# Vector engine order around the two feed-forward entries: weight residuals, token residuals and the overflow flag

A Trainium2 kernel in raw Bass, reviewed for correctness before it was run.

## The reference

~~~python
import jax, jax.numpy as jnp
from jax import lax
import numpy as np
D_MODEL = 1024
BATCH = 1
SEQ = 256
DEPTH = 2
CHUNK = 64
Q_BLOCK = 128
CONV_WIDTH = 1024
CONV_GROUPS = 16
CONV_K = 3
MLA_HEADS = 16
QK_NOPE = 64
QK_ROPE = 32
V_DIM = 64
Q_LORA = 256
KV_LORA = 128
ROPE_THETA = 10000.0
N_BRANCH = 2
D_FF_DENSE = 2816
N_EXPERTS = 8
TOP_K = 2
D_FF_EXPERT = 1792
N_DENSE = (DEPTH + 1) // 2
N_MOE = DEPTH // 2
EPS = 1e-6
IN_SIZES = (CONV_WIDTH, CONV_WIDTH, CONV_WIDTH, Q_LORA, KV_LORA + QK_ROPE, N_BRANCH * D_MODEL)
IN_COLS = sum(IN_SIZES)
kernel_name = "hybrid_shortconv_mla_moe_trunk"
def rmsnorm(x, g):
    xf = x.astype(jnp.float32)
    inv = lax.rsqrt(jnp.mean(xf * xf, axis=-1, keepdims=True) + EPS)
    return (xf * inv).astype(x.dtype) * g
def rope_tables(positions):
    inv_freq = ROPE_THETA ** (-jnp.arange(0, QK_ROPE, 2, dtype=jnp.float32) / QK_ROPE)
    ang = positions.astype(jnp.float32)[..., None] * inv_freq
    return jnp.cos(ang), jnp.sin(ang)
def apply_rope(t, cos, sin):
    t1, t2 = jnp.split(t, 2, axis=-1)
    cos = cos.astype(t.dtype)
    sin = sin.astype(t.dtype)
    return jnp.concatenate([t1 * cos - t2 * sin, t1 * sin + t2 * cos], axis=-1)
def short_conv_mixer(gate_b, gate_c, u, conv_w, w_out):
    z = gate_c * u
    z = lax.conv_general_dilated(
        z, conv_w.astype(z.dtype), window_strides=(1,), padding=[(CONV_K - 1, 0)],
        dimension_numbers=("NWC", "WIO", "NWC"), feature_group_count=CONV_WIDTH)
    return (gate_b * z) @ w_out
def chunk_causal_attention(q_nope, q_rope, k_nope, k_rope, v):
    B, S, H, _ = q_nope.shape
    n_blk = S // Q_BLOCK
    scale = (QK_NOPE + QK_ROPE) ** -0.5
    k_chunk = jnp.arange(S) // CHUNK
    def to_blocks(t):
        return jnp.moveaxis(t.reshape((B, n_blk, Q_BLOCK) + t.shape[2:]), 1, 0)
    def one_block(args):
        blk, qn, qr = args
        s = (jnp.einsum("bqhd,bkhd->bhqk", qn, k_nope).astype(jnp.float32)
             + jnp.einsum("bqhr,bkr->bhqk", qr, k_rope).astype(jnp.float32)) * scale
        q_chunk = (blk * Q_BLOCK + jnp.arange(Q_BLOCK)) // CHUNK
        mask = k_chunk[None, :] <= q_chunk[:, None]
        s = jnp.where(mask[None, None], s, -jnp.inf)
        p = jax.nn.softmax(s, axis=-1).astype(v.dtype)
        return jnp.einsum("bhqk,bkhd->bqhd", p, v)
    o = lax.map(one_block, (jnp.arange(n_blk), to_blocks(q_nope), to_blocks(q_rope)))
    return jnp.moveaxis(o, 0, 1).reshape(B, S, H, V_DIM)
def mla_mixer(c_q, c_kv_full, cos, sin, g_q, g_kv, w_uq, w_ukv, w_o):
    B, S, _ = c_q.shape
    c_q = rmsnorm(c_q, g_q)
    q = (c_q @ w_uq).reshape(B, S, MLA_HEADS, QK_NOPE + QK_ROPE)
    q_nope = q[..., :QK_NOPE]
    q_rope = apply_rope(q[..., QK_NOPE:], cos[:, :, None, :], sin[:, :, None, :])
    c_kv = rmsnorm(c_kv_full[..., :KV_LORA], g_kv)
    k_rope = apply_rope(c_kv_full[..., KV_LORA:], cos, sin)
    kv = (c_kv @ w_ukv).reshape(B, S, MLA_HEADS, QK_NOPE + V_DIM)
    k_nope = kv[..., :QK_NOPE]
    v = kv[..., QK_NOPE:]
    o = chunk_causal_attention(q_nope, q_rope, k_nope, k_rope, v)
    return o.reshape(B, S, MLA_HEADS * V_DIM) @ w_o
def swiglu(t, w_gate, w_up, w_down):
    return (jax.nn.silu(t @ w_gate) * (t @ w_up)) @ w_down
def moe_swiglu(x, w_router, w_gate, w_up, w_down):
    B, S, D = x.shape
    t = x.reshape(B * S, D)
    logits = (t @ w_router).astype(jnp.float32)
    top_vals, top_idx = lax.top_k(logits, TOP_K)
    top_w = jax.nn.softmax(top_vals, axis=-1)
    gates = jnp.sum(jax.nn.one_hot(top_idx, N_EXPERTS, dtype=jnp.float32) * top_w[..., None], axis=1)
    out = jnp.zeros_like(t)
    for e in range(N_EXPERTS):
        out = out + gates[:, e:e + 1].astype(t.dtype) * swiglu(t, w_gate[e], w_up[e], w_down[e])
    return out.reshape(B, S, D)
def setup_inputs(seed: int = 0) -> dict:
    key = jax.random.key(seed)
    ks = jax.random.split(key, 32)
    def nrm(k, shape, fan_in):
        return jax.random.normal(k, shape, jnp.float32) * (fan_in ** -0.5)
    def gain(k, shape):
        return 1.0 + 0.05 * jax.random.normal(k, shape, jnp.float32)
    x = jax.random.normal(ks[0], (BATCH, SEQ, D_MODEL), jnp.float32)
    offset = jax.random.randint(ks[1], (BATCH,), 0, 64, dtype=jnp.int32) * CHUNK
    positions = offset[:, None] + jnp.arange(SEQ, dtype=jnp.int32)[None, :]
    H = MLA_HEADS
    return {
        "x": x,
        "positions": positions,
        "norm_mix": gain(ks[2], (DEPTH, D_MODEL)),
        "w_in": nrm(ks[3], (DEPTH, D_MODEL, IN_COLS), D_MODEL),
        "b_gate": 0.02 * jax.random.normal(ks[4], (DEPTH, N_BRANCH * D_MODEL), jnp.float32),
        "conv_w": nrm(ks[5], (DEPTH, CONV_K, 1, CONV_WIDTH), CONV_K),
        "w_conv_out": nrm(ks[6], (DEPTH, CONV_WIDTH, D_MODEL), CONV_WIDTH),
        "norm_q": gain(ks[7], (DEPTH, Q_LORA)),
        "norm_kv": gain(ks[8], (DEPTH, KV_LORA)),
        "w_uq": nrm(ks[9], (DEPTH, Q_LORA, H * (QK_NOPE + QK_ROPE)), Q_LORA),
        "w_ukv": nrm(ks[10], (DEPTH, KV_LORA, H * (QK_NOPE + V_DIM)), KV_LORA),
        "w_attn_out": nrm(ks[11], (DEPTH, H * V_DIM, D_MODEL), H * V_DIM),
        "w_mix_out": nrm(ks[12], (DEPTH, D_MODEL, D_MODEL), D_MODEL),
        "norm_ffn": gain(ks[13], (DEPTH, D_MODEL)),
        "dense_w_gate": nrm(ks[14], (N_DENSE, D_MODEL, D_FF_DENSE), D_MODEL),
        "dense_w_up": nrm(ks[15], (N_DENSE, D_MODEL, D_FF_DENSE), D_MODEL),
        "dense_w_down": nrm(ks[16], (N_DENSE, D_FF_DENSE, D_MODEL), D_FF_DENSE),
        "router_w": nrm(ks[17], (N_MOE, D_MODEL, N_EXPERTS), D_MODEL),
        "moe_w_gate": nrm(ks[18], (N_MOE, N_EXPERTS, D_MODEL, D_FF_EXPERT), D_MODEL),
        "moe_w_up": nrm(ks[19], (N_MOE, N_EXPERTS, D_MODEL, D_FF_EXPERT), D_MODEL),
        "moe_w_down": nrm(ks[20], (N_MOE, N_EXPERTS, D_FF_EXPERT, D_MODEL), D_FF_EXPERT),
        "norm_final": gain(ks[21], (D_MODEL,)),
    }
def reference(x, positions, norm_mix, w_in, b_gate, conv_w, w_conv_out, norm_q, norm_kv,
              w_uq, w_ukv, w_attn_out, w_mix_out, norm_ffn, dense_w_gate, dense_w_up,
              dense_w_down, router_w, moe_w_gate, moe_w_up, moe_w_down, norm_final):
    cos, sin = rope_tables(positions)
    split_at = [int(v) for v in np.cumsum(IN_SIZES)[:-1]]
    h = x
    for layer in range(DEPTH):
        xn = rmsnorm(h, norm_mix[layer])
        proj = xn @ w_in[layer]
        gate_b, gate_c, u, c_q, c_kv_full, gate_logits = jnp.split(proj, split_at, axis=-1)
        y_a = short_conv_mixer(gate_b, gate_c, u, conv_w[layer], w_conv_out[layer])
        y_b = mla_mixer(c_q, c_kv_full, cos, sin, norm_q[layer], norm_kv[layer],
                        w_uq[layer], w_ukv[layer], w_attn_out[layer])
        g_a, g_b = jnp.split(jax.nn.sigmoid(gate_logits + b_gate[layer]), N_BRANCH, axis=-1)
        h = h + (g_a * y_a + g_b * y_b) @ w_mix_out[layer]
        xn = rmsnorm(h, norm_ffn[layer])
        i = layer // 2
        if layer % 2 == 0:
            f = swiglu(xn, dense_w_gate[i], dense_w_up[i], dense_w_down[i])
        else:
            f = moe_swiglu(xn, router_w[i], moe_w_gate[i], moe_w_up[i], moe_w_down[i])
        h = h + f
    return rmsnorm(h, norm_final)
_drawn_inputs = setup_inputs
def setup_inputs(seed=0):
    import zlib
    import numpy as np
    out = dict(_drawn_inputs(seed))
    spreads = {}
    factors = {'norm_q': 2.828, 'norm_kv': 3.466}
    for name, (base, spread) in spreads.items():
        noise = np.random.default_rng([zlib.crc32(name.encode()), seed]).standard_normal(out[name].shape)
        drawn = base * np.exp(spread * noise) if base else spread * noise
        out[name] = __import__('jax').numpy.asarray(drawn.astype(out[name].dtype))
    for name, factor in factors.items():
        out[name] = (out[name] * factor).astype(out[name].dtype)
    return out
~~~

## The kernel before

This version passed the check below.

Parts that the change does not touch are left out, as marked.

~~~python
from contextlib import ExitStack
import concourse.bass as bass
import numpy as np
from concourse import mybir
F32 = mybir.dt.float32
F32R = mybir.dt.float32r
I32 = mybir.dt.int32
U32 = mybir.dt.uint32
ACT = mybir.ActivationFunctionType
ALU = mybir.AluOpType
AX = mybir.AxisListType.X
ds = bass.ds
P = 128
D = 1024
KC = D // P
S = 256
NT = S // P
DEPTH = 2
CHUNK = 64
CONV_K = 3
HEADS, NOPE, ROPE, VD = 16, 64, 32, 64
QK = NOPE + ROPE
RH = ROPE // 2
Q_LORA, KV_LORA = 256, 128
LAT = Q_LORA + KV_LORA + ROPE
LC = (Q_LORA + KV_LORA) // P
F_DENSE, F_EXPERT, EXPERTS = 2816, 1792, 8
EPS = 1e-6
THETA = 10000.0
SCALE = float(QK) ** -0.5
MASKED = -1e30
NB = 512
HB = 256
HC = HB // P
SLOT = 2048
G_CHUNKS = ((0, 3), (3, 3), (6, 2))
COL_B, COL_C, COL_U, COL_LAT, COL_G = 0, D, 2 * D, 3 * D, 3 * D + LAT
BLK_LAT, BLK_CU, BLK_B, BLK_GATE0, BLK_UQ, BLK_UKV, BLK_CONV, BLK_GATE, BLK_ATT, BLK_MIX, MIXER = (
    0, 1, 5, 7, 8, 9, 10, 12, 15, 17, 19)
DENSE, EXPERT = F_DENSE // HB, F_EXPERT // HB
MIX = (0, MIXER + DENSE)
FFN = (MIXER, 2 * MIXER + DENSE)
SLAB_SIZES = tuple(n * NB for _, n in G_CHUNKS)
LAT_SIZES = tuple(n * LAT for _, n in G_CHUNKS)
UQ_SIZES = (2 * NB,) * 3
UKV_SIZES = (2 * NB, NB, NB)
FFN_SIZES = (SLOT,) * 3
# ... lines 48 to 54 left out
GRANULE_AHEAD = {6 * g + s: (BLK_GATE + g + 1, j) for g in range(3) for s, j in ((2, 0), (4, 1), (6, 2))}
PAIR_CU, PAIR_B, PAIR_GATE0, PAIR_UQ, PAIR_UKV, PAIR_CONV, PAIR_GATE, PAIR_ATT, PAIR_MIX, PAIRS = (
    0, 4, 6, 7, 10, 14, 16, 19, 21, 23)
GATE_BLK = (BLK_GATE0, BLK_GATE, BLK_GATE + 1, BLK_GATE + 2)
GATE_PAIR = (PAIR_GATE0, PAIR_GATE, PAIR_GATE + 1, PAIR_GATE + 2)
GATE_SLOTS = 6
def build_trunk(nc, x, positions, norm_mix, w_in, b_gate, conv_w, w_conv_out, norm_q, norm_kv, w_uq, w_ukv,
# ... lines 62 to 64 left out
    with ctx:
# ... lines 66 to 79 left out
        def sem(name):
            return ctx.enter_context(nc.semaphore(name))
# ... lines 82 to 91 left out
        NCOL = DEPTH * (CONV_K * KC + LC)
# ... lines 93 to 135 left out
        bank = [ctx.enter_context(nc.psum_tensor(f"bank{i}", [P, NB], F32)) for i in range(8)]
        B_QK, B_S, B_PT, B_O = 4, 5, 6, 7
        B_T = 4
        B_LAT, B_LT = 4, 6
# ... lines 140 to 164 left out
        B_GU, B_HT = 4, 6
        B_XHI, B_XLO, B_SELT = (2, 3), (5, 7), 2
        B_BACK = ((2, 3), (5, 7))
        OUTS = 1 + PAIRS
# ... lines 169 to 173 left out
        def wait_residual(eng, N):
# ... lines 175 to 179 left out
            else:
                eng.wait_ge(h_new, (4, 4 + 4 * EXPERTS)[N // 2 - 1])
        def wait_out(eng, L, pair, t):
            if pair == PAIR_UKV and t == 1:
# ... lines 184 to 193 left out
        def expert_round(eng, r, step):
# ... lines 195 to 206 left out
            turn(EXPERTS // 2 - 1, True)
        def second_round(eng, round_of, after=None):
            eng.wait_ge(flag_made, 1)
            over = eng.value_load(flag[0:1, 0:1], min_val=0, max_val=1)
            with eng.If(over > 0):
# ... lines 212 to 216 left out
        def _(sp):
# ... lines 218 to 252 left out
            for L in range(DEPTH):
                B = MIX[L]
# ... lines 255 to 298 left out
            for t in range(NT):
                sp.wait_ge(xs_made, 4 * NT + t + 1)
                sp.dma_start(out[0, t * P:(t + 1) * P, :], xs[:, t, :]).then_inc(stored, 16)
            sp.wait_ge(stored, 16 * NT)
        @block.gpsimd
# ... lines 304 to 365 left out
        def _(act):
# ... lines 367 to 375 left out
            def square_tile(N):
                wait_residual(act, N)
                act.activation(xs[:, 0, :], h[:, 0, :], ACT.Square, accum_out=sq_sum[:, 0:1]).then_inc(sq_act, 1)
            def transposed_hi(use, dst, banks=range(4)):
                for n in banks:
# ... lines 381 to 387 left out
            def mixer(L):
                B = MIX[L]
# ... lines 390 to 510 left out
            F = FFN[0]
            hi(F + 1, 0, SLOT, F, True)
            silu(F, 0)
            hi(F + 1, 1, SLOT, F, True)
            with act.Fori(1, DENSE - 1) as i:
                ffn_step(F + i, i, F, True)
# ... lines 517 to 519 left out
            hi(MIX[1], 1, LAT_SIZES[1], MIX[1])
            hi(F + DENSE - 1, 2, SLOT, F, True)
            hidden_hi(DENSE - 1)
            mixer(1)
            square_tile(3)
            transposed_hi(7, aT_hi)
            for t in range(NT):
                act.activation(xn_hi[:, t, :], xs[:, t, :], ACT.Copy).then_inc(xn_hi_made, 1)
            act.wait_ge(lmax_made, 1)
            act.activation(rt[:, :, 5, 0:1], rt[:, :, 4, 0:1], ACT.Exp).then_inc(lexp_made, 1)
# ... lines 530 to 541 left out
            def experts(r):
                F0, E0, fb0 = FFN[1] + EXPERT * EXPERTS * r, EXPERTS * r, DENSE + EXPERT * EXPERTS * r
                gathered_hi(E0, 0)
                sel_transposed(E0, 0)
                for j in range(2 if r else 0):
                    expert_hi(F0, j, 0, 0)
                def step(e, i, x, gather, back, ahead):
                    b, fb = F0 + EXPERT * e + i, fb0 + EXPERT * e + i
                    if not (isinstance(e, int) and e == 0 and i == 0):
                        expert_hi(b - 1, 2, x, i - 1)
                        if back:
                            output_hi(F0 + EXPERT * (e - 1), E0 + e - 1)
                        hidden_hi_1(fb - 1)
                    if gather and i == 4:
# ... lines 556 to 563 left out
                    else:
                        expert_hi(b, 2, x, i)
                        hidden_hi_1(fb)
                        output_hi(F0 + EXPERT * e, E0 + e)
                expert_round(act, r, step)
            def expert_hi(b, j, x, i):
# ... lines 570 to 578 left out
            experts(0)
            second_round(act, experts, lambda: act.wait_ge(h_new, 4 + 8 * EXPERTS))
            square_tile(4)
        @block.vector
        def _(dve):
            links = [0]
            def link(*ins):
# ... lines 586 to 588 left out
                dve.wait_ge(dve_link, links[0])
            def lo(b, j, n):
                dve.wait_ge(hi_made[j], b + 1)
                dve.tensor_tensor(w_lo[:, j, 0:n], raw[:, b % 2, j, 0:n], w_hi[:, j, 0:n].bitcast(F32),
                                  ALU.subtract).then_inc(lo_made[j], 1)
            def los(L, b):
                for j in range(3 if b < MIXER else 2):
                    lo(MIX[L] + b, j, mixer_sizes(b)[j])
            def square_tile(N):
                wait_residual(dve, N)
                dve.tensor_tensor_reduce(out=xs[:, 1, :], in0=h[:, 1, :], in1=h[:, 1, :], scale=1.0, scalar=0.0,
                                         op0=ALU.mult, op1=ALU.add, accum_out=sq_sum[:, 1:2]).then_inc(sq_dve, 1)
            def scale_tokens(N):
                dve.wait_ge(rstd_made, N + 1)
                dve.wait_ge(gain_in, 16 * (N + 1))
                for t in range(NT):
                    dve.scalar_tensor_tensor(out=xs[:, t, :], in0=h[:, t, :], scalar=rstd[:, t:t + 1], in1=gain[:, :],
                                             op0=ALU.mult, op1=ALU.mult).then_inc(xs_made, 1)
            def transposed_lo(use, dst, dst_hi, banks=range(4)):
                for n in banks:
                    dve.wait_ge(tr_hi, 4 * use + n + 1)
                    dve.tensor_tensor(dst[:, 2 * n:2 * n + 2, :], bank[B_T + n][:, :].rearrange("p (c s) -> p c s", s=S),
                                      dst_hi[:, 2 * n:2 * n + 2, :].bitcast(F32), ALU.subtract).then_inc(tr_lo, 1)
            def heads_of(t, d):
                return t.rearrange("p (h d) -> p h d", d=d)
            def rotary_table():
                dve.wait_ge(pos_in, 16 * NT)
                dve.wait_ge(consts_made, 1)
                link(dve.tensor_copy(posf[:, :], pos_i[:, :]))
                link(*[dve.tensor_scalar(turns[:, 0, t, :], freq[:, :], posf[:, t:t + 1], None, ALU.mult) for t in range(NT)])
                magic = 1.5 * 2.0 ** 23
                two_pi = 2.0 * np.pi
                part1 = float(np.float32(6.28125))
                part2 = float(np.floor((two_pi - part1) * 2.0 ** 20) / 2.0 ** 20)
                part3 = float(np.float32(two_pi - part1 - part2))
                link(dve.tensor_scalar(turns[:, 1], turns[:, 0], 1.0 / two_pi, magic, ALU.mult, ALU.add))
                link(dve.tensor_scalar(turns[:, 2], turns[:, 1], magic, None, ALU.subtract))
                for part in (part1, part2, part3):
                    link(dve.scalar_tensor_tensor(out=turns[:, 0], in0=turns[:, 2], scalar=-part, in1=turns[:, 0],
                                                  op0=ALU.mult, op1=ALU.add))
                link(dve.tensor_scalar(ang[:, 0], turns[:, 0], 3.1415925, -3.1415925, ALU.min, ALU.max))
                dve.tensor_scalar(ang[:, 1], ang[:, 0], 0.5, None, ALU.mult).then_inc(angle_made, 1)
                dve.wait_ge(sines_made, 1)
                dve.tensor_copy(sin[:, :, :], ang[:, 2])
# ... lines 633 to 637 left out
            def mixer(L):
                B = MIX[L]
# ... lines 640 to 645 left out
                if L == 0:
                    los(0, BLK_LAT)
                else:
                    lo(B, 2, LAT_SIZES[2])
                scale_tokens(2 * L)
                transposed_lo(4 * L, aT_lo, aT_hi)
                if L == 0:
                    rotary_table()
                los(L, BLK_CU)
                if L == 0:
                    channel_constants()
# ... lines 657 to 659 left out
                link(dve.tensor_tensor(kt[0], k1, cos[:, :, :], ALU.mult), dve.tensor_tensor(kt[1], k2, sin[:, :, :], ALU.mult),
                     dve.tensor_tensor(kt[2], k1, sin[:, :, :], ALU.mult), dve.tensor_tensor(kt[3], k2, cos[:, :, :], ALU.mult))
                link(dve.tensor_tensor(k_rope[:, :, 0:RH], kt[0], kt[1], ALU.subtract),
                     dve.tensor_tensor(k_rope[:, :, RH:], kt[2], kt[3], ALU.add))
                for p in range(6):
                    los(L, BLK_CU + p + 1)
                    if p == 1:
                        for c in range(LC):
                            dve.wait_ge(lat_hi, LC * L + (2 if c < 2 else 3))
                            dve.scalar_tensor_tensor(out=lT_lo[:, c, :], in0=bank[B_LT + c // 2][:, c % 2 * S:(c % 2 + 1) * S],
                                                     scalar=cols[:, DEPTH * CONV_K * KC + L * LC + c:][:, 0:1],
                                                     in1=lT_hi[:, c, :].bitcast(F32), op0=ALU.mult,
                                                     op1=ALU.subtract).then_inc(lat_lo, 1)
                    if p == 3:
                        for t in range(NT):
                            wait_read(dve, L, PAIR_B - 1, t)
                            dve.tensor_tensor(proj[:, 0, t, :], proj[:, 0, t, :], proj[:, 1, t, :], ALU.mult).then_inc(z_made, 1)
                    if p == 4:
                        dve.wait_ge(z_in, 4 * L + 4)
                        tap = [[cols[:, (L * CONV_K + n) * KC + c:][:, 0:1] for c in range(KC)] for n in range(CONV_K)]
                        link(*[dve.tensor_scalar(acc[:, c, :], zT[:, c, :], tap[2][c], None, ALU.mult) for c in range(KC)])
                        for back in (1, 2):
                            link(*[dve.scalar_tensor_tensor(out=acc[:, c, back:], in0=zT[:, c, 0:S - back], scalar=tap[2 - back][c],
                                                            in1=acc[:, c, back:], op0=ALU.mult, op1=ALU.add) for c in range(KC)])
                lo(B + BLK_UQ, 0, UQ_SIZES[0])
                for n in range(4):
                    part = acc[:, 2 * n:2 * n + 2, :]
                    dve.wait_ge(b_tr, 4 * L + n + 1)
                    dve.tensor_tensor(part, part, bank[B_T + n][:, :].rearrange("p (c s) -> p c s", s=S), ALU.mult).then_inc(prod_made, 1)
                for n in range(4):
                    part = acc[:, 2 * n:2 * n + 2, :]
                    dve.wait_ge(prod_hi, 4 * L + n + 1)
                    dve.tensor_tensor(bT_lo[:, 2 * n:2 * n + 2, :], part, bT_hi[:, 2 * n:2 * n + 2, :].bitcast(F32),
                                      ALU.subtract).then_inc(prod_lo, 1)
                lo(B + BLK_UQ, 1, UQ_SIZES[1])
                dve.wait_ge(bias_in, 32 * (L + 1))
                add_bias(0)
                lo(B + BLK_UQ, 2, UQ_SIZES[2])
                for j in range(3):
                    lo(B + BLK_UKV, j, UKV_SIZES[j])
                for c in range(4):
                    wait_out(dve, L, PAIR_UKV + c, 0)
# ... lines 702 to 704 left out
                    if c:
                        lo(B + BLK_CONV, c - 1, SLAB_SIZES[c - 1])
                for t in range(NT):
                    dve.tensor_copy(heads_of(k[:, t, :], QK)[:, :, NOPE:],
# ... lines 709 to 715 left out
                    link(dve.tensor_tensor(r[0], q1, c_b, ALU.mult), dve.tensor_tensor(r[1], q2, s_b, ALU.mult),
                         dve.tensor_tensor(r[2], q1, s_b, ALU.mult), dve.tensor_tensor(r[3], q2, c_b, ALU.mult))
                    dve.tensor_tensor(q1, r[0], r[1], ALU.subtract).then_inc(heads_ready, 1)
                    dve.tensor_tensor(q2, r[2], r[3], ALU.add).then_inc(heads_ready, 1)
                los(L, BLK_CONV + 1)
                los(L, BLK_GATE)
                for n in range(HEADS + 3):
                    if 2 <= n <= HEADS + 1:
# ... lines 724 to 727 left out
                    if 1 <= n <= HEADS:
# ... lines 729 to 731 left out
                        link(dve.scalar_tensor_tensor(out=s_buf[:, :], in0=bank[B_S][:, 0:3 * P], scalar=SCALE, in1=mask[:, :],
                                                      op0=ALU.mult, op1=ALU.add))
                        dve.reduce_max(neg_max[:, 0:1], s_buf[:, 0:P], AX, negate=True).then_inc(max_made, 1)
                        dve.reduce_max(neg_max[:, 1:2], s_buf[:, P:3 * P], AX, negate=True).then_inc(max_made, 1)
                    if n >= 3:
                        dve.wait_ge(o_made, HEADS * L + n - 2)
                        dve.wait_ge(inv_made, HEADS * L + n - 2)
                        for t in range(NT):
                            dve.tensor_scalar(xs[:, t, (n - 3) * VD:(n - 2) * VD], bank[B_O][:, t * VD:(t + 1) * VD],
                                              row_inv[(n - 1) % 2][:, t:t + 1], None, ALU.mult).then_inc(o_in, 1)
                    if n == HEADS + 2:
                        transposed_lo(4 * L + 1, aT_lo, aT_hi, (0, 1))
                    if n and n % GATE_SLOTS == 0:
                        add_bias(n // GATE_SLOTS)
                    if n in GRANULE_AHEAD:
                        b, j = GRANULE_AHEAD[n]
                        lo(B + b, j, SLAB_SIZES[j])
                transposed_lo(4 * L + 1, aT_lo, aT_hi, (2, 3))
                for t in range(NT):
                    dve.wait_ge(gate_made, NT * L + t + 1)
                    wait_read(dve, L, PAIR_CONV + 1, t)
                    link(dve.tensor_tensor(mixed[:, t, :], mixed[:, t, :], gates[:, t, 0:D], ALU.mult))
                los(L, BLK_ATT + 1)
                for u in range(2):
                    for t in range(NT):
                        wait_out(dve, L, PAIR_ATT + u, t)
                        g_b, m = gates[:, t, D + u * NB:D + (u + 1) * NB], mixed[:, t, u * NB:(u + 1) * NB]
                        dve.tensor_tensor(g_b, g_b, bank[2 * ((PAIR_ATT + u) % 2) + t][:, :], ALU.mult).then_inc(dve_out[t], 1)
                        wait_read(dve, L, PAIR_ATT + u, t)
                        dve.tensor_tensor(m, m, g_b, ALU.add).then_inc(m_made, 1)
                    if u == 0:
                        lo(B + BLK_MIX, 0, SLAB_SIZES[0])
                        transposed_lo(4 * L + 2, bT_lo, bT_hi, (0, 1))
                        lo(B + BLK_MIX, 1, SLAB_SIZES[1])
                lo(B + BLK_MIX, 2, SLAB_SIZES[2])
                transposed_lo(4 * L + 2, bT_lo, bT_hi, (2, 3))
                los(L, BLK_MIX + 1)
                for u in range(2):
                    for t in range(NT):
                        wait_out(dve, L, PAIR_MIX + u, t)
                        part = h[:, t, u * NB:(u + 1) * NB]
                        dve.tensor_tensor(part, part, bank[2 * ((PAIR_MIX + u) % 2) + t][:, :], ALU.add).then_inc(dve_out[t], 1)
                    if u == 0:
                        los(L, MIXER)
            def hidden(fb):
                for t in range(NT):
                    dve.wait_ge(silu_made, 2 * fb + t + 1)
                    dve.tensor_tensor(hid[:, t, :], sg[:, t, :], bank[B_GU + t][:, HB:2 * HB], ALU.mult).then_inc(hid_made, 1)
            def hidden_lo(fb):
                dve.wait_ge(hT_hi_made, fb + 1)
                dve.tensor_tensor(hT_lo[:, :, :], bank[B_HT][:, :].rearrange("p (c s) -> p c s", s=S),
                                  hT_hi[:, :, :].bitcast(F32), ALU.subtract).then_inc(hT_lo_made, 1)
            def ffn_step(F, fb, ahead):
                lo(F - 1, 2, SLOT)
                hidden_lo(fb - 1)
                if ahead:
                    lo(F + 1, 0, SLOT)
                    hidden(fb)
                    lo(F + 1, 1, SLOT)
            mixer(0)
            dve.wait_ge(rw_hi_made, 1)
            dve.tensor_tensor(rw_lo[:, :], rwt[:, :], rw_hi[:, :].bitcast(F32), ALU.subtract).then_inc(rw_lo_made, 1)
            square_tile(1)
            scale_tokens(1)
            transposed_lo(3, aT_lo, aT_hi)
            F = FFN[0]
            lo(F + 1, 0, SLOT)
            hidden(0)
            lo(F + 1, 1, SLOT)
            with dve.Fori(1, DENSE - 1) as i:
                ffn_step(F + i, i, True)
            ffn_step(F + DENSE - 1, DENSE - 1, False)
            lo(MIX[1], 0, LAT_SIZES[0])
            hidden(DENSE - 1)
            lo(MIX[1], 1, LAT_SIZES[1])
            lo(F + DENSE - 1, 2, SLOT)
            hidden_lo(DENSE - 1)
            for t in range(NT):
                dve.wait_ge((down_made, used[2])[t], (1, F + DENSE)[t])
                for u in range(2):
                    part = h[:, t, u * NB:(u + 1) * NB]
                    dve.tensor_tensor(part, part, bank[2 * t + u][:, :], ALU.add).then_inc(h_new, 1)
            mixer(1)
            square_tile(3)
            scale_tokens(3)
            transposed_lo(7, aT_lo, aT_hi)
            for t in range(NT):
                dve.wait_ge(xn_hi_made, t + 1)
                dve.tensor_tensor(xn_lo[:, t, :], xs[:, t, :], xn_hi[:, t, :].bitcast(F32), ALU.subtract).then_inc(xn_lo_made, 1)
            lg, mx, ix, ixf, df, w1, w2, pick = (rt[:, :, n, :] for n in range(8))
            iota_e, chose1, chose2 = (rt[:, :, n, :] for n in (8, 9, 10))
            dve.wait_ge(logitsT_made, 1)
            dve.tensor_copy(hid[0:EXPERTS, 0, :], bank[2][0:EXPERTS, 0:S]).then_inc(logitsT_in, 1)
            dve.wait_ge(logits_made, 1)
            link(*[dve.tensor_copy(lg[:, t, :], bank[t][:, 0:EXPERTS]) for t in range(NT)])
            link(*[dve.memset(iota_e[:, :, n:n + 1], float(n)) for n in range(EXPERTS)])
            link(*[dve.max(mx[:, t, :], lg[:, t, :]) for t in range(NT)])
            link(*[dve.max_index(ix[:, t, :].bitcast(U32), mx[:, t, :], lg[:, t, :]) for t in range(NT)])
            link(dve.tensor_copy(ixf, ix.bitcast(U32)))
            dve.tensor_tensor(df[:, :, 0:1], mx[:, :, 1:2], mx[:, :, 0:1], ALU.subtract).then_inc(lmax_made, 1)
            for t in range(NT):
                dve.tensor_scalar(chose1[:, t, :], iota_e[:, t, :], ixf[:, t, 0:1], None, ALU.is_equal).then_inc(dve_link, 1)
                dve.tensor_scalar(chose2[:, t, :], iota_e[:, t, :], ixf[:, t, 1:2], None, ALU.is_equal).then_inc(dve_link, 1)
            links[0] += 2 * NT
            dve.wait_ge(dve_link, links[0])
            dve.tensor_tensor(chosen[:, :, :], chose1, chose2, ALU.add).then_inc(chosen_made, 1)
            dve.wait_ge(lexp_made, 1)
            link(dve.tensor_scalar(w1[:, :, 1:2], w1[:, :, 0:1], 1.0, None, ALU.add))
            link(dve.reciprocal(w1[:, :, 2:3], w1[:, :, 1:2]))
            link(dve.tensor_tensor(w1[:, :, 3:4], w1[:, :, 0:1], w1[:, :, 2:3], ALU.mult))
            for t in range(NT):
                link(dve.tensor_scalar(pick[:, t, :], iota_e[:, t, :], ixf[:, t, 0:1], w1[:, t, 2:3], ALU.is_equal, ALU.mult),
                     dve.tensor_scalar(w2[:, t, :], iota_e[:, t, :], ixf[:, t, 1:2], w1[:, t, 3:4], ALU.is_equal, ALU.mult))
                link(dve.tensor_tensor(expert_gate[:, t, :], pick[:, t, :], w2[:, t, :], ALU.add))
            dve.wait_ge(iota_made, 2)
            link(dve.tensor_copy(slot_no[:, :], iota_i[:, :]))
            dve.wait_ge(chosen_made, 1)
            dve.wait_ge(ranks_made, 1)
            for t in range(NT):
                link(dve.tensor_tensor(token_slot[:, t, :], chosen[:, t, :], bank[t][:, EXPERTS:2 * EXPERTS], ALU.mult))
            link(dve.tensor_scalar(token_slot[:, :, :], token_slot[:, :, :], -1.0, None, ALU.add))
            def expert_lo(b, j, x, i):
                dve.wait_ge(hi_made[j], b + 1)
                dve.tensor_tensor(w_lo[:, j, :], raw[:, (FFN[1] + x * EXPERT + i) % 2, j, :], w_hi[:, j, :].bitcast(F32),
                                  ALU.subtract).then_inc(lo_made[j], 1)
            def choose(r, e, E, x):
                for t in range(NT):
                    dve.tensor_scalar(sel[:, x, t, :], slot_no[:, r * P:(r + 1) * P], token_slot[:, t, ds(e, 1)], None,
                                      ALU.is_equal).then_inc(sel_made, 1)
            def gathered_lo(E, x):
                dve.wait_ge(x_lo_tr, E + 1)
                for n, b in enumerate(B_XLO):
                    dve.tensor_copy(aT_lo[:, 4 * n:4 * n + 4, x * P:(x + 1) * P],
                                    bank[b][:, :].rearrange("p (c s) -> p c s", s=P)).then_inc(x_lo_in, 1)
            def output_lo(E):
                for u in range(2):
                    dve.wait_ge(y_hi_made, 2 * E + u + 1)
                    dve.tensor_tensor(y_lo[:, u * NB:(u + 1) * NB], bank[u][:, :], y_hi[:, u * NB:(u + 1) * NB].bitcast(F32),
                                      ALU.subtract).then_inc(y_lo_made, 1)
            def add_outputs(e, E):
                for t in range(NT):
                    dve.wait_ge(back_made, 2 * E + t + 1)
                    for u in range(2):
                        part = h[:, t, u * NB:(u + 1) * NB]
                        dve.scalar_tensor_tensor(out=part, in0=bank[B_BACK[t][u]][:, :], scalar=expert_gate[:, t, ds(e, 1)],
                                                 in1=part, op0=ALU.mult, op1=ALU.add).then_inc(h_new, 1)
            def hidden_1(fb):
                dve.wait_ge(silu_made, fb + DENSE + 1)
                dve.tensor_tensor(hid[:, 0, :], sg[:, 0, :], bank[B_GU][:, HB:2 * HB], ALU.mult).then_inc(hid_made, 1)
            def hidden_lo_1(fb):
                dve.wait_ge(hT_hi_made, fb + 1)
                dve.tensor_tensor(hT_lo[:, :, 0:P], bank[B_HT][:, 0:HC * P].rearrange("p (c s) -> p c s", s=P),
                                  hT_hi[:, :, 0:P].bitcast(F32), ALU.subtract).then_inc(hT_lo_made, 1)
            def experts(r):
                F0, E0, fb0 = FFN[1] + EXPERT * EXPERTS * r, EXPERTS * r, DENSE + EXPERT * EXPERTS * r
                choose(r, 0, E0, 0)
                gathered_lo(E0, 0)
                for j in range(2 if r else 0):
                    expert_lo(F0, j, 0, 0)
                def step(e, i, x, gather, back, ahead):
                    b, fb = F0 + EXPERT * e + i, fb0 + EXPERT * e + i
                    if not (isinstance(e, int) and e == 0 and i == 0):
                        expert_lo(b - 1, 2, x, i - 1)
                        if back:
                            output_lo(E0 + e - 1)
                        hidden_lo_1(fb - 1)
                    if gather and i == 2:
                        choose(r, e + 1, E0 + e + 1, 1 - x)
                    if gather and i == 4:
                        gathered_lo(E0 + e + 1, 1 - x)
                    if ahead:
                        expert_lo(b + 1, 0, x, i + 1)
                    hidden_1(fb)
                    if ahead:
                        expert_lo(b + 1, 1, x, i + 1)
                        if back:
                            add_outputs(e - 1, E0 + e - 1)
                    else:
                        expert_lo(b, 2, x, i)
                        hidden_lo_1(fb)
                        output_lo(E0 + e)
                        add_outputs(e, E0 + e)
                expert_round(dve, r, step)
            link(dve.tensor_copy(counts[:, :], bank[0][:, 2 * EXPERTS:3 * EXPERTS]))
            link(dve.reduce_max(small[:, 40:41], counts[:, :], AX))
            link(dve.tensor_scalar(small[:, 41:42], small[:, 40:41], float(P), None, ALU.is_gt))
            dve.tensor_copy(flag[:, :], small[:, 41:42]).then_inc(flag_made, 1)
            experts(0)
            second_round(dve, experts, lambda: dve.wait_ge(h_new, 4 + 8 * EXPERTS))
            square_tile(4)
            scale_tokens(4)
        @block.tensor
        def _(pe):
            def product(dst, x_hi, x_lo, b_hi, b_lo, start, stop):
                pe.matmul(dst, x_hi, b_hi, start=start, stop=False)
                pe.matmul(dst, x_hi, b_lo, start=False, stop=False)
                return pe.matmul(dst, x_lo, b_hi, start=False, stop=stop)
            def tile(m, c, t):
                return m[:, c, t * P:(t + 1) * P]
            def w(j, c, n, width, m):
                return m[:, j, c * width:c * width + n]
            def slab(L, b, pair, x_hi, x_lo, use=None, after_granule_0=None):
                for j, (c0, nc_) in enumerate(G_CHUNKS):
                    if use is not None:
                        pe.wait_ge(tr_lo, 4 * use + (c0 + nc_ + 1) // 2)
                    pe.wait_ge(lo_made[j], MIX[L] + b + 1)
                    for t in range(NT):
                        if j == 0:
                            wait_pair_free(pe, L, pair, t)
                        dst = bank[2 * (pair % 2) + t][:, :]
                        for c in range(nc_):
# ... lines 943 to 946 left out
                    last.then_inc(used[j], 1)
                    if j == 0 and after_granule_0 is not None:
                        after_granule_0()
            def transpose_tokens(src, use, halves=(0, 1)):
# ... lines 951 to 957 left out
            def transpose_normed(N):
                for t in range(NT):
                    pe.wait_ge(xs_made, NT * N + t + 1)
                    for n in range(4):
                        for c in (2 * n, 2 * n + 1):
                            last = pe.transpose(bank[B_T + n][:, (c % 2) * S + t * P:(c % 2) * S + (t + 1) * P],
                                                xs[:, t, c * P:(c + 1) * P], ident[:, :])
                        if t == NT - 1:
                            last.then_inc(tr_made, 1)
            def mixer(L):
# ... lines 968 to 1027 left out
                for n in range(HEADS + 3):
# ... lines 1029 to 1072 left out
                    if n == HEADS + 2:
                        pe.wait_ge(qk_in, HEADS * (L + 1))
                        pe.wait_ge(max_made, 2 * HEADS * (L + 1))
                        pe.wait_ge(o_in, 2 * (HEADS * L + HEADS // 2))
                        transpose_tokens(lambda t: xs[:, t, :], tr_made, (0,))
                    if n >= 3:
                        pe.wait_ge(p_in, HEADS * L + n - 2)
# ... lines 1080 to 1085 left out
                def half(src, u, sem_ready, value):
# ... lines 1087 to 1089 left out
                    return transposes
                slab(L, BLK_ATT, PAIR_ATT, aT_hi, aT_lo, 4 * L + 1, half(lambda t: xs[:, t, :], 1, o_in, 2 * HEADS * (L + 1)))
                slab(L, BLK_ATT + 1, PAIR_ATT + 1, aT_hi, aT_lo, None, half(lambda t: mixed[:, t, :], 0, m_made, 4 * L + 2))
                slab(L, BLK_MIX, PAIR_MIX, bT_hi, bT_lo, 4 * L + 2, half(lambda t: mixed[:, t, :], 1, m_made, 4 * L + 4))
                slab(L, BLK_MIX + 1, PAIR_MIX + 1, bT_hi, bT_lo)
# ... lines 1095 to 1130 left out
            F = FFN[0]
# ... lines 1132 to 1144 left out
            for c in range(KC):
                pe.wait_ge(tr_lo, 28 + c // 2 + 1)
                e8 = slice(c * EXPERTS, (c + 1) * EXPERTS)
                last = product(bank[2][0:EXPERTS, 0:S], rw_hi[:, e8], rw_lo[:, e8], aT_hi[:, c, :], aT_lo[:, c, :],
                               c == 0, c == KC - 1)
            last.then_inc(logitsT_made, 1)
            pe.wait_ge(logitsT_in, 1)
            for t in range(NT):
                last = pe.transpose(bank[t][:, 0:EXPERTS], hid[0:EXPERTS, 0, t * P:(t + 1) * P], ident[0:EXPERTS, 0:EXPERTS])
            last.then_inc(logits_made, 1)
            pe.wait_ge(chosen_made, 1)
            pe.wait_ge(iota_made, 2)
            ranks = slice(EXPERTS, 2 * EXPERTS)
            pe.matmul(bank[0][:, ranks], tri[:, :], chosen[:, 0, :], start=True, stop=True)
            pe.matmul(bank[1][:, ranks], ones[:, :], chosen[:, 0, :], start=True, stop=False)
            pe.matmul(bank[1][:, ranks], tri[:, :], chosen[:, 1, :], start=False, stop=True)
            for t in range(NT):
                last = pe.matmul(bank[0][:, 2 * EXPERTS:3 * EXPERTS], ones[:, :], chosen[:, t, :], start=t == 0, stop=t == 1)
            last.then_inc(ranks_made, 1)
            def gather(E, x, part, src, made):
# ... lines 1165 to 1185 left out
                pe.wait_ge(lo_made[j], b + 1)
                if j == 0:
                    pe.wait_ge(hid_made, fb + DENSE)
                for c in range(4):
                    last = product(bank[B_GU][:, :], tile(aT_hi, 4 * j + c, x), tile(aT_lo, 4 * j + c, x),
                                   w(j, c, NB, NB, w_hi), w(j, c, NB, NB, w_lo), j == 0 and c == 0, j == 1 and c == 3)
                last.then_inc(used[j], 1)
            def expert_transposes(fb):
                pe.wait_ge(hid_made, fb + DENSE + 1)
                for c in range(HC):
                    last = pe.transpose(bank[B_HT][:, c * P:(c + 1) * P], hid[:, 0, c * P:(c + 1) * P], ident[:, :])
                last.then_inc(hid_tr, 1)
            def expert_down(b, fb, i):
                pe.wait_ge(hT_lo_made, fb + 1)
                pe.wait_ge(lo_made[2], b + 1)
                for u in range(2):
                    for c in range(HC):
                        last = product(bank[u][:, :], tile(hT_hi, c, 0), tile(hT_lo, c, 0),
                                       w_hi[:, 2, c * D + u * NB:c * D + (u + 1) * NB], w_lo[:, 2, c * D + u * NB:c * D + (u + 1) * NB],
                                       i == 0 and c == 0, i == EXPERT - 1 and c == HC - 1)
                last.then_inc(used[2], 1)
            def experts(r):
                F0, E0, fb0 = FFN[1] + EXPERT * EXPERTS * r, EXPERTS * r, DENSE + EXPERT * EXPERTS * r
                pe.wait_ge(sel_made, 2 * E0 + 2)
                pe.wait_ge(xn_lo_made, NT)
                if r:
                    pe.wait_ge(h_new, 4 + 4 * EXPERTS)
                gather(E0, 0, B_XHI, xn_hi, x_hi_tr)
                gather(E0, 0, B_XLO, xn_lo, x_lo_tr)
                transpose_sel(E0, 0)
                pe.wait_ge(x_lo_in, 2 * E0 + 2)
                def step(e, i, x, gather_next, back, ahead):
                    b, fb, E = F0 + EXPERT * e + i, fb0 + EXPERT * e + i, E0 + e
                    first = isinstance(e, int) and e == 0 and i == 0
                    if gather_next and i == 3:
                        pe.wait_ge(sel_made, 2 * (E + 1) + 2)
                        pe.wait_ge(h_new, 4 + 4 * E)
                    if i == 0 and not first:
                        pe.wait_ge(x_lo_in, 2 * E + 2)
                    expert_gate_up(b, fb, x, 0)
                    if gather_next and i == 3:
                        gather(E + 1, 1 - x, B_XHI, xn_hi, x_hi_tr)
                    if not first:
                        expert_transposes(fb - 1)
                    expert_gate_up(b, fb, x, 1)
                    if gather_next and i == 3:
                        gather(E + 1, 1 - x, B_XLO, xn_lo, x_lo_tr)
                    if gather_next and i == 4:
                        transpose_sel(E + 1, 1 - x)
                    if back:
                        bring_back(E - 1, 1 - x)
                    if not first:
                        expert_down(b - 1, fb - 1, (i - 1) % EXPERT)
# ... lines 1239 to 1245 left out
_INS = ["x", "positions", "norm_mix", "w_in", "b_gate", "conv_w", "w_conv_out", "norm_q", "norm_kv", "w_uq", "w_ukv",
        "w_attn_out", "w_mix_out", "norm_ffn", "dense_w_gate", "dense_w_up", "dense_w_down", "router_w",
        "moe_w_gate", "moe_w_up", "moe_w_down", "norm_final"]
def kernel(**inputs):
# ... lines 1250 to 1255 left out
    for name in _INS:
        a = _np.ascontiguousarray(inputs[name])
        arrays[f"in_{name}"] = a
        args.append(nc.dram_tensor(f"in_{name}", a.shape, _mybir.dt.from_np(a.dtype), kind="ExternalInput").ap())
    args.append(nc.dram_tensor("out_0", (1, S, D), F32, kind="ExternalOutput").ap())
# ... lines 1261 to 1264 left out
~~~

## The change

The change shortens the Vector engine's work ahead of each feed-forward part. Only granule 0 of the first feed-forward block is split inside the mixer. Granule 1 is split after the normalised activations are transposed in layer 0, and after the first expert choice in layer 1. The token residual `xn_lo` and the overflow flag move behind `choose(0, ...)` into `split_tokens`. TensorE can then begin the high-part gather as soon as `xn_hi` and `sel` exist, and it waits for `xn_lo` only before the low-part gather.

~~~diff
--- before.py
+++ after.py
@@ -771,9 +771,9 @@
                         wait_out(dve, L, PAIR_MIX + u, t)
                         part = h[:, t, u * NB:(u + 1) * NB]
                         dve.tensor_tensor(part, part, bank[2 * ((PAIR_MIX + u) % 2) + t][:, :], ALU.add).then_inc(dve_out[t], 1)
                     if u == 0:
-                        los(L, MIXER)
+                        lo(B + MIXER, 0, SLOT)
             def hidden(fb):
                 for t in range(NT):
                     dve.wait_ge(silu_made, 2 * fb + t + 1)
                     dve.tensor_tensor(hid[:, t, :], sg[:, t, :], bank[B_GU + t][:, HB:2 * HB], ALU.mult).then_inc(hid_made, 1)
@@ -794,8 +794,9 @@
             square_tile(1)
             scale_tokens(1)
             transposed_lo(3, aT_lo, aT_hi)
             F = FFN[0]
+            lo(F, 1, SLOT)
             lo(F + 1, 0, SLOT)
             hidden(0)
             lo(F + 1, 1, SLOT)
             with dve.Fori(1, DENSE - 1) as i:
@@ -814,11 +815,8 @@
             mixer(1)
             square_tile(3)
             scale_tokens(3)
             transposed_lo(7, aT_lo, aT_hi)
-            for t in range(NT):
-                dve.wait_ge(xn_hi_made, t + 1)
-                dve.tensor_tensor(xn_lo[:, t, :], xs[:, t, :], xn_hi[:, t, :].bitcast(F32), ALU.subtract).then_inc(xn_lo_made, 1)
             lg, mx, ix, ixf, df, w1, w2, pick = (rt[:, :, n, :] for n in range(8))
             iota_e, chose1, chose2 = (rt[:, :, n, :] for n in (8, 9, 10))
             dve.wait_ge(logitsT_made, 1)
             dve.tensor_copy(hid[0:EXPERTS, 0, :], bank[2][0:EXPERTS, 0:S]).then_inc(logitsT_in, 1)
@@ -857,8 +855,16 @@
             def choose(r, e, E, x):
                 for t in range(NT):
                     dve.tensor_scalar(sel[:, x, t, :], slot_no[:, r * P:(r + 1) * P], token_slot[:, t, ds(e, 1)], None,
                                       ALU.is_equal).then_inc(sel_made, 1)
+            def split_tokens():
+                for t in range(NT):
+                    dve.wait_ge(xn_hi_made, t + 1)
+                    dve.tensor_tensor(xn_lo[:, t, :], xs[:, t, :], xn_hi[:, t, :].bitcast(F32), ALU.subtract).then_inc(xn_lo_made, 1)
+                link(dve.tensor_copy(counts[:, :], bank[0][:, 2 * EXPERTS:3 * EXPERTS]))
+                link(dve.reduce_max(small[:, 40:41], counts[:, :], AX))
+                link(dve.tensor_scalar(small[:, 41:42], small[:, 40:41], float(P), None, ALU.is_gt))
+                dve.tensor_copy(flag[:, :], small[:, 41:42]).then_inc(flag_made, 1)
             def gathered_lo(E, x):
                 dve.wait_ge(x_lo_tr, E + 1)
                 for n, b in enumerate(B_XLO):
                     dve.tensor_copy(aT_lo[:, 4 * n:4 * n + 4, x * P:(x + 1) * P],
@@ -884,8 +890,11 @@
                                   hT_hi[:, :, 0:P].bitcast(F32), ALU.subtract).then_inc(hT_lo_made, 1)
             def experts(r):
                 F0, E0, fb0 = FFN[1] + EXPERT * EXPERTS * r, EXPERTS * r, DENSE + EXPERT * EXPERTS * r
                 choose(r, 0, E0, 0)
+                if r == 0:
+                    split_tokens()
+                    expert_lo(F0, 1, 0, 0)
                 gathered_lo(E0, 0)
                 for j in range(2 if r else 0):
                     expert_lo(F0, j, 0, 0)
                 def step(e, i, x, gather, back, ahead):
@@ -911,12 +920,8 @@
                         hidden_lo_1(fb)
                         output_lo(E0 + e)
                         add_outputs(e, E0 + e)
                 expert_round(dve, r, step)
-            link(dve.tensor_copy(counts[:, :], bank[0][:, 2 * EXPERTS:3 * EXPERTS]))
-            link(dve.reduce_max(small[:, 40:41], counts[:, :], AX))
-            link(dve.tensor_scalar(small[:, 41:42], small[:, 40:41], float(P), None, ALU.is_gt))
-            dve.tensor_copy(flag[:, :], small[:, 41:42]).then_inc(flag_made, 1)
             experts(0)
             second_round(dve, experts, lambda: dve.wait_ge(h_new, 4 + 8 * EXPERTS))
             square_tile(4)
             scale_tokens(4)
@@ -1206,12 +1211,13 @@
                 last.then_inc(used[2], 1)
             def experts(r):
                 F0, E0, fb0 = FFN[1] + EXPERT * EXPERTS * r, EXPERTS * r, DENSE + EXPERT * EXPERTS * r
                 pe.wait_ge(sel_made, 2 * E0 + 2)
-                pe.wait_ge(xn_lo_made, NT)
+                pe.wait_ge(xn_hi_made, NT)
                 if r:
                     pe.wait_ge(h_new, 4 + 4 * EXPERTS)
                 gather(E0, 0, B_XHI, xn_hi, x_hi_tr)
+                pe.wait_ge(xn_lo_made, NT)
                 gather(E0, 0, B_XLO, xn_lo, x_lo_tr)
                 transpose_sel(E0, 0)
                 pe.wait_ge(x_lo_in, 2 * E0 + 2)
                 def step(e, i, x, gather_next, back, ahead):
~~~

## The check

The check is the build for the chip, then a run in the instruction-level simulator with its race detector on. The run must end, and the outputs must be finite and agree with the reference within bounds. The ways it can end:

A. it passes
B. a data race: two accesses to the same memory (SBUF, PSUM or DRAM) that nothing orders, a PSUM bank conflict among them
C. a semaphore race: a wait that different increments can meet, or an increment or clear that is not ordered with a wait and can change what the wait sees
D. deadlock or hang: instructions wait on each other for ever, whether the build finds the cycle, the simulator stops, or the run times out
E. NaN or inf turns up in an output or on the way
F. wrong values: finite, but they differ from the reference by more than the check allows
G. a read of memory that was never written or still holds another tile's data, or an access out of bounds
H. the build refuses the kernel: no space, an operand or instruction that the hardware rules do not allow, or a check of the builder such as low-precision accumulation
I. the chip stops the program with an error

## The review, before the run

**Granule counts.** The old `los(L, MIXER)` split granules 0 and 1 of block `MIX[L] + MIXER`. The new code splits granule 0 there. In layer 0, `lo(F, 1, SLOT)` runs before `lo(F + 1, 1, SLOT)`, so `lo_made[1]` still rises one block at a time. In layer 1, `expert_lo(F0, 1, 0, 0)` stands in for it. FFN[1] = 2·19 + 11 = 49 = MIX[1] + 19, and its raw slot is (49 + 0 + 0) % 2 = 1, the same as `b % 2` in `lo`. With `r == 0` the later `range(2 if r else 0)` loop is empty, so nothing is counted twice. Round 1 is unchanged.

**Deadlock at the later splits.** Both wait on `hi_made[1]` at F + 1. The old Vector stream waited for this before its `u == 1` residual add, and ScalarE's `square_tile` needs that add. ScalarE therefore makes it inside its mixer, independently of the normalisation. TensorE needs `lo_made[1]` only at granule 1 of the first block, after `tr_lo` or `x_lo_in`. In layer 0, `lo(F, 1)` precedes `lo(F + 1, 0)` and `hidden(0)`, so no cycle appears.

**Load queue.** A load into raw slot (F + 2, 1) presumably waits for this later `lo_made[1]`. If the gain or router load sat behind it on the same queue, `scale_tokens` would hang. Those lines are not shown. An issue during the mixer is natural. This is a residual doubt.

**First gather.** TensorE waits `sel_made >= 2`, then `xn_hi_made >= 2`, and writes banks 2 and 3.
- Bank 2's logits were read before `logitsT_in`.
- Banks 2 and 3 also held a mixer output pair, read before the residual, `xs_made` and the transposes.
- `sel_made` follows the router arithmetic on the Vector engine, so dropping the early `xn_lo_made` wait loses no ordering that this gather uses.
- The low gather into banks 5 and 7 reads `xn_lo` behind `pe.wait_ge(xn_lo_made, NT)`. The earlier transposes in those banks were read before `tr_lo` reached 32.

ScalarE may now overwrite `aT_hi` while `split_tokens` runs. `split_tokens` reads only `xs`, `xn_hi`, bank 0, `counts` and `small`. The earlier readers of `aT_hi` finished before `logitsT_made`.

**Counts in bank 0.** They are now read after `choose`. TensorE next writes bank 0 in `expert_down`. Before that it waits for `x_lo_in`, which `gathered_lo` raises after the `link` that waited for the counts copy. The intervening TensorE writes go to banks 2, 3, 5, 7 and 4, so there is no collision. `ranks_made` was already awaited for `token_slot`.

**`xs` lifetime.** It is now read after `hid`, `rt`, `token_slot` and `sel` are written. The next visible writers are the `square_tile(4)` calls, which come after `h_new`. The chain is `xn_lo_made`, low gather, experts, `add_outputs`, so this is ordered. It would fail if one of those small buffers were a view of `xs`. The allocation lines are not shown. SBUF is tight, but the mixer buffers offer enough dead space. This deserves the least trust.

**`xn_lo` lifetime.** Its storage was already live through the router work, so a later write overlaps nothing new.

**Links and flag.** `split_tokens` is emitted once, outside any loop or `If`, so the Python count in `links` matches `dve_link`. `choose` follows the `link` on `token_slot`. `flag_made` is still raised once, before any engine reaches `second_round`.

**Semaphores.** `xn_hi_made` is raised only by ScalarE, twice. The new TensorE wait needs both increments.

**Numerics and shapes.** The operands, the dtypes and the order of accumulation are unchanged. `w_lo[:, 1, :]` covers the same slot as `0:SLOT`, provided the tensor is SLOT wide as its other expert uses imply.

Chances: A 84%, B 5%, C 1%, D 5%, E 1%, F 2%, G 1%, H 1%, I 0%.

Forecast: A

## The result

The version passed the check.

## Which parts matter

Each of these was run through the same check:

- the change without its part at lines 915 to 918 (from `link(dve.tensor_copy(counts[:, :], bank[0][:, 2 * EXPERTS:3 * EXPERTS]`) of the kernel before: passed the check
- the change without its part at lines 1210 to 1214 (from `pe.wait_ge(xn_lo_made, NT)`) of the kernel before: passed the check

## Why

The full change passed. Leaving out either of the two parts tried alone also passed. The rest is a reading of the printed code.

**Token residual and first low gather.** TensorE reads `xn_lo` in `gather(E0, 0, B_XLO, xn_lo, x_lo_tr)`. `pe.wait_ge(xn_lo_made, NT)` stands directly before it, and `split_tokens` raises that semaphore twice with NT = 2. The high gather does not read `xn_lo`, and `pe.wait_ge(xn_hi_made, NT)` covers its source.

The run that kept the old `xn_lo_made` wait ahead of both gathers passed. The finer wait is therefore not needed for correctness. The earlier wait closes no cycle, because the Vector engine reaches `split_tokens()` without waiting for a gather.

**Position of `split_tokens()`.** On the Vector engine it precedes `gathered_lo(E0, 0)`, whose first line waits on `x_lo_tr`. If it came after, TensorE would hold at `xn_lo_made`, before the gather that raises `x_lo_tr`. The Vector engine would hold at `x_lo_tr`, before the residual that raises `xn_lo_made`. Each would wait for the other. Not run.

**Bank 0 counts.** The Vector engine copies the counts inside a `link`, which waits on `dve_link` before going on. `gathered_lo` comes later in that stream and raises `x_lo_in`. TensorE waits `pe.wait_ge(x_lo_in, 2 * E0 + 2)` before its first step, so `expert_down` cannot overwrite bank 0 before the copy. The read after `ranks_made` was already ordered by the wait ahead of `token_slot`.

`expert_down` also waits for `hT_lo_made`, which the Vector engine first raises for the experts in its second step. Moving the copy behind that `hidden_lo_1` without a new wait would leave the overwrite unordered. Not run.

**Flag.** `second_round` waits `eng.wait_ge(flag_made, 1)`, and `split_tokens` raises it once. With the old four lines kept as well, the same flag was computed and raised twice, and the check still passed. The deletion removes repeated work and is not what makes the version correct. `link` counts in Python, but `split_tokens` is emitted once, outside any loop, so the count matches.

**Granule 1 counts.** Each block must raise `lo_made[1]` once. `los(L, MIXER)` did so for granules 0 and 1. The new code keeps granule 0 there and adds `lo(F, 1, SLOT)` in layer 0 and `expert_lo(F0, 1, 0, 0)` in layer 1. FFN[1] = 49 = MIX[1] + MIXER, so the block number and the raw slot (49 % 2 = 1) are unchanged.

The slip here would be to drop one replacement. In layer 1, `expert_gate_up` would hold at `pe.wait_ge(lo_made[j], b + 1)` for j = 1. The Vector engine's next increment of `lo_made[1]` stands after `hidden_1(fb)`, which waits for `silu_made` and so for that product. The ScalarE part of the chain is not printed, and this was not run.

**`xs` held longer.** `split_tokens` now reads `xs` after the router arithmetic and the first `choose`. The next visible writes are in `square_tile(4)`, which comes after the experts.

**Not settled.** No run isolated the `los` to `lo` move or the move of `xn_lo`. The allocation lines and the load queue are not printed. The pass with the race detector on is consistent with no harmful overlap and no queue cycle, but the lines that ensure this cannot be quoted. No timing is shown, so the gain is open.

## On a chip

The simulator pass does not show how the engines' real timing falls out on the new order. The Trainium skill's page "PSUM — Partial Sum Buffer" says the chip neither arbitrates nor stalls when two engines touch one bank and quadrant at once, so the bank 0 order must come from semaphore waits, here the `link` wait followed by `x_lo_in` and then `hT_lo_made`. No chip run and no timing is shown.

## The review in hindsight

The forecast was right. The step that decided it was pairing each removed line with its replacement: granule 1 with "`expert_lo(F0, 1, 0, 0)` stands in for it", and the late counts read with "`x_lo_in`, which `gathered_lo` raises after the `link` that waited for the counts copy".

One list was incomplete. The review says the TensorE writes before `expert_down` "go to banks 2, 3, 5, 7 and 4". `expert_transposes` also runs before it and writes `bank[B_HT]`, which is bank 6. That is not bank 0, so the conclusion stands.

The review noted that `flag_made` "is still raised once". The run with both copies kept shows that a second raise also passed the check, so the single raise was not a condition for passing. It also did not spell out that `split_tokens()` must come before `gathered_lo(E0, 0)`, the position on which the absence of that cycle rests.

Its two open doubts, a buffer sharing storage with `xs` and the load queue, were named as resting on lines not printed. The pass is consistent with both being safe.

## What to carry to other kernels

When work is moved later on one engine, pair every removed increment with its new place, and check that the new place precedes any wait in the same engine's stream that depends on it, directly or through another engine. Check also that a read moved later still finishes before a semaphore that the buffer's next writer waits for, as the counts copy does through `x_lo_in`. A wait moved closer to its use can be a matter of speed alone: here the earlier `xn_lo_made` wait passed as well.
